# A change to a kernel

A Trainium2 kernel in Tile for eight cores. Each change is traced through the code before it is run; then its result is given, and at the end why.

## The inputs

From the reference program:

~~~python
D_MODEL = 1024
BATCH = 1
SEQ = 256
DEPTH = 2
CHUNK = 64
Q_BLOCK = 128
RMS_EPS = 1e-6
LRU_WIDTH = D_MODEL // 2
LRU_BLOCKS = 8
LRU_BLOCK_DIM = LRU_WIDTH // LRU_BLOCKS
CONV_WIDTH = 4
LRU_C = 8.0
MLSTM_WIDTH = D_MODEL // 2
MLSTM_HEADS = 4
MLSTM_HEAD_DIM = MLSTM_WIDTH // MLSTM_HEADS
AB_IN_COLS = 2 * LRU_WIDTH + 4 * MLSTM_WIDTH + 2 * MLSTM_HEADS
AB_OUT_WIDTH = LRU_WIDTH + MLSTM_WIDTH
DIFF_HEADS = 8
DIFF_V_DIM = D_MODEL // DIFF_HEADS
DIFF_QK_DIM = DIFF_V_DIM // 2
DIFF_WIDTH = DIFF_HEADS * DIFF_V_DIM
N_GROUPS = 4
EXPERTS_PER_GROUP = 8
N_EXPERTS = N_GROUPS * EXPERTS_PER_GROUP
TOP_K = 2
EXPERT_FF = D_MODEL // 2
N_AB_LAYERS = (DEPTH + 1) // 2
N_DIFF_LAYERS = DEPTH // 2
kernel_name = 'chunk_causal_hybrid_rglru_mlstm_diffattn_hmoe'
~~~

The reference program's inputs, by name, type and shape, before any split over the cores:

~~~text
x: bfloat16 [1, 256, 1024]
norm_mix_g: bfloat16 [2, 1024]
norm_ffn_g: bfloat16 [2, 1024]
ab_w_in: bfloat16 [1, 1024, 3080]
ab_w_out: bfloat16 [1, 1024, 1024]
lru_conv_w: bfloat16 [1, 4, 512]
lru_conv_b: bfloat16 [1, 512]
lru_w_r: bfloat16 [1, 8, 64, 64]
lru_b_r: bfloat16 [1, 512]
lru_w_i: bfloat16 [1, 8, 64, 64]
lru_b_i: bfloat16 [1, 512]
lru_lambda: bfloat16 [1, 512]
mlstm_b_i: bfloat16 [1, 4]
mlstm_b_f: bfloat16 [1, 4]
mlstm_norm_g: bfloat16 [1, 4, 128]
diff_w_qkv: bfloat16 [1, 1024, 3072]
diff_w_o: bfloat16 [1, 1024, 1024]
diff_lambda_q1: bfloat16 [1, 64]
diff_lambda_k1: bfloat16 [1, 64]
diff_lambda_q2: bfloat16 [1, 64]
diff_lambda_k2: bfloat16 [1, 64]
diff_norm_g: bfloat16 [1, 8, 128]
moe_w_group: bfloat16 [2, 1024, 4]
moe_b_group: bfloat16 [2, 4]
moe_w_expert: bfloat16 [2, 1024, 32]
moe_b_expert: bfloat16 [2, 32]
moe_w_up: bfloat16 [2, 32, 1024, 1024]
moe_w_down: bfloat16 [2, 32, 512, 1024]
final_norm_g: bfloat16 [1024]
~~~

## The kernel

This version passes the check below. Parts that the changes do not touch are left out, as marked.

~~~python
import math
import numpy as np
import ml_dtypes
import concourse.bass as bass
from concourse import mybir
BF = mybir.dt.bfloat16
F32 = mybir.dt.float32
I32 = mybir.dt.int32
AF = mybir.ActivationFunctionType
ALU = mybir.AluOpType
AX = mybir.AxisListType
G8 = [list(range(8))]
EPS = 1e-6
BIG = 1e30
CAP = 48
DEPTH = 5
N0, N1, N2, N3, N4, N5 = 18, 6, 31, 5, 15, 5
X3 = ("core_a", "core_b", "hbm")
X2 = ("core_a", "core_b")
def input_shard_spec():
    return {
        "ab_w_out": (None, None, X3),
# ... lines 23 to 38 left out
SHARE = {
    "xt": "b0", "o": "b0", "xn": "b1", "xg": "b1", "xnT": "b2", "ot": "b2", "ysn": "b2",
    "w_qkv": "w_all", "w_o": "w_out", "r6": "r3", "junk": "yall", "junk2": "rc",
    "t_ri": "f0", "sl0": "f0", "xap": "f1", "sl1": "f1", "th": "f2", "sl2": "f2", "av": "f3", "sl3": "f3",
    "s2": "f4", "dg": "f4", "ux": "f5", "hs": "f6", "xc": "f7", "rbc": "f7",
    "gel": "f8", "sx0": "f9", "ga": "f9", "sx1": "fa", "g2": "fa", "hqs0": "hq", "hqs1": "hq",
    "h0own": "ha", "hmoe0": "ha", "hmoe1": "ha", "hmix0": "hb", "hmix1": "hb",
    "wT": "g0", "pr0": "g0", "pT": "g1", "pr1": "g1", "qT": "g2", "q1": "g2", "kT": "g3", "k1": "g3",
    "sx2": "f9", "sx3": "fa",
}
# ... lines 49 to 51 left out
    ident = (p == f).astype(np.float32)
# ... lines 53 to 66 left out
def kernel(tc, ins, outs):
    nc = tc.nc
    out = outs[0]
    from contextlib import ExitStack
    with ExitStack() as es:
        sp = es.enter_context(tc.sbuf_pool(name="sb", bufs=1))
        wp = es.enter_context(tc.sbuf_pool(name="wts", bufs=5))
        pp = es.enter_context(tc.psum_pool(name="ps", bufs=4))
        ET = mybir.EngineType
        with tc.manual_schedule(engines={ET.PE, ET.Activation, ET.DVE, ET.SP}):
            _body(tc, nc, ins, out, sp, wp, pp)
def _body(tc, nc, ins, out, sp, wp, pp):
    def T(shape, dt, name, tag=None):
        tag = tag or name
        return sp.tile(shape, dt, name=name, tag=SHARE.get(tag, tag))
    def ps(dt=F32, tag="psb"):
        n = 512 if dt == F32 else 1024
        return pp.tile([128, n], dt, name=tag, tag=tag)
    def py(dt=F32):
        return ps(dt, "psy")
    ET = mybir.EngineType
    mm = nc.tensor.matmul
    act = nc.scalar.activation
    V = nc.vector
    ts, tt_, stt = V.tensor_scalar, V.tensor_tensor, V.scalar_tensor_tensor
# ... lines 92 to 98 left out
    LNEXP, EXPT, SILU = "natural_log_exp_and_others", "exp_and_others", "silu_and_others"
# ... lines 100 to 103 left out
    ident, tri, ones, mneg, iota = (
        cb[:, 0:128], cb[:, 128:256], cb[:, 256:384], cb[:, 384:512], cb[:, 512:512 + CAP])
# ... lines 106 to 165 left out
    def after(i, j):
        tc.add_manual_dep(i.ins, j.ins.name, mybir.DependencyInfo(
            mybir.DependencyClass.Sync, mybir.DependencyReason.DATA), reason="pace")
    def pload(dst, src):
        i = nc.sync.dma_start(out=dst, in_=src)
        if len(paced) >= DEPTH:
            after(i, paced[-DEPTH])
        paced.append(i)
        return i
    def load_pair(l, q):
        es = (2 * q, 2 * q + 1)
        for e in es:
            wup[l, e] = wp.tile([128, 8, 1024], BF, name="wup", tag="wup")
            wdn[l, e] = wp.tile([128, 4, 1024], BF, name="wdn", tag="wdn")
# ... lines 180 to 191 left out
        w_qkv.append(T([128, 8, 3, 128], BF, name="w_qkv"))
# ... lines 193 to 203 left out
    def stream(n, gate=None):
        for m, i in zip(range(n), loads):
            if m == 0 and gate is not None:
                after(i, gate)
    stream(N0)
    def warm(n):
        p = ps()
        for _ in range(n):
            mm(p[:], lhsT=ident, rhs=cb[:, 0:512], start=True, stop=True)
    one_c = T([128, 1], F32, name="one_c")
    V.memset(one_c[:], 1.0)
    eps_c = T([128, 1], F32, name="eps_c")
    V.memset(eps_c[:], EPS)
    zr = T([1, 256], F32, name="zr")
    V.memset(zr[:], 0.0)
    xap = T([128, 131], F32, name="xap")
    V.memset(xap[0:64, 0:3], 0.0)
    v1 = T([128, 2, 129], BF, name="v1")
    V.memset(v1[:, :, 128:129], 1.0)
    hts = [T([128, 4, 64], BF, name=f"ht{e}") for e in range(4)]
    for e in range(4):
        V.memset(hts[e][:], 0.0)
    PG = T([128, 2, 4, 64], BF, name="PG")
    V.memset(PG[:], 0.0)
    ssx = T([128, 2], F32, name="ssx")
    junk = T([128, 1024], BF, name="junk")
    junk2 = T([128, 1024], BF, name="junk2")
    rsx = T([128, 2], F32, name="rsx")
    xn = T([128, 2, 1024], BF, name="xn")
    act(junk[:], xt[:, 0, :], AF.Square, accum_out=ssx[:, 0:1])
    stt(junk2[:], xt[:, 1, :], 1.0, xt[:, 1, :], ALU.mult, ALU.mult, accum_out=ssx[:, 1:2])
    def rstd(dst, src, n):
        act(dst, src, AF.Ln, bias=eps_c[:], scale=1.0 / n)
        act(dst, dst, AF.Exp, scale=-0.5)
    warm(6)
    rstd(rsx[:], ssx[:], 1024)
    for a in range(2):
        ts(xn[:, a, :], xt[:, a, :], rsx[:, a:a + 1], None, ALU.mult)
    V.tensor_copy(xo[:], xt[:, :, bass.ds(pidv * 128, 128)])
    gT = T([128, 32], F32, name="gT")
    p = ps(BF)
    nc.tensor.transpose(p[:, 0:32], rowa[:], ident[0:32, 0:32])
    act(gT[:], p[:, 0:32], AF.Copy)
    cf = T([128, 384], F32, name="cf")
    act(cf[:], cb[:, 0:384], AF.Copy)
    identf, trif, onesf = cf[:, 0:128], cf[:, 128:256], cf[:, 256:384]
    xnT = T([128, 8, 256], BF, name="xnT")
    ptr = [py(BF), py(BF)]
    for a in range(2):
        for k in range(8):
            nc.tensor.transpose(ptr[k // 4][:, (k % 4) * 256 + a * 128:(k % 4) * 256 + a * 128 + 128],
                                xn[:, a, k * 128:k * 128 + 128], ident)
    for k in range(8):
        src = ptr[k // 4][:, (k % 4) * 256:(k % 4) * 256 + 256]
        if k % 2 == 0:
            act(xnT[:, k, :], src, AF.Copy, scale=gT[:, k:k + 1])
        else:
            ts(xnT[:, k, :], src, gT[:, k:k + 1], None, ALU.mult)
    pf = T([128, 9], F32, name="pf")
    p = ps(BF)
    nc.tensor.transpose(p[:, 0:9], rows[:], ident[0:9, 0:9])
    V.tensor_copy(pf[:], p[:, 0:9])
    lsl = T([128, 4], F32, name="lsl")
    ts(lsl[:, 0:1], pf[:, 1:2], 0.0, None, ALU.min)
    stt(lsl[:, 1:2], lsl[:, 0:1], 2.0, pf[:, 1:2], ALU.mult, ALU.subtract)
    act(lsl[:, 2:3], lsl[:, 1:2], AF.Exp)
    act(lsl[:, 2:3], lsl[:, 2:3], AF.Ln, bias=one_c[:])
    tt_(lsl[:, 3:4], lsl[:, 0:1], lsl[:, 2:3], ALU.subtract)
    l4 = T([128, 1], F32, name="l4")
    ts(l4[:], lsl[:, 3:4], 4.0, None, ALU.mult)
    hb = T([128, 2], F32, name="hb")
    ts(hb[:], pf[:, 2:4], 0.5, None, ALU.mult)
    p_xa, p_xa2, p_ga, p_ga2 = py(), py(), ps(), ps()
    for k in range(8):
        mm(p_xa[0:64, 3:131], lhsT=w_ag[:, k, 0, :], rhs=xnT[:, k, 0:128], start=k == 0, stop=k == 7)
        mm(p_xa2[64:128, 0:131], lhsT=w_ag[:, k, 0, :], rhs=xnT[:, k, 125:256], start=k == 0, stop=k == 7)
    p_vo = py()
    for a in range(2):
        for k in range(8):
            mm(p_vo[:, a * 256:a * 256 + 200], lhsT=xnT[:, k, a * 128:a * 128 + 128], rhs=w_vo[:, k, :],
               start=k == 0, stop=k == 7)
    for k in range(8):
        mm(p_ga[0:64, 0:128], lhsT=w_ag[:, k, 1, :], rhs=xnT[:, k, 0:128], start=k == 0, stop=k == 7)
        mm(p_ga2[64:128, 0:128], lhsT=w_ag[:, k, 1, :], rhs=xnT[:, k, 128:256], start=k == 0, stop=k == 7)
    V.tensor_copy(xap[0:64, 3:131], p_xa[0:64, 3:131])
    act(xap[64:128, 0:131], p_xa2[64:128, 0:131], AF.Copy)
    xc = T([128, 128], F32, name="xc")
    ts(xc[:], xap[:, 3:131], pf[:, 7:8], pf[:, 0:1], ALU.mult, ALU.add)
    stt(xc[:], xap[:, 0:128], pf[:, 4:5], xc[:], ALU.mult, ALU.add)
    stt(xc[:], xap[:, 1:129], pf[:, 5:6], xc[:], ALU.mult, ALU.add)
# ... lines 294 to 300 left out
        tt_(if2[:, :, s:s + 1], g8[:, :, bass.ds(hdv + 4 * s, 1)],
            mb[:, s:s + 1].unsqueeze(1).to_broadcast([128, 2, 1]), ALU.add)
    fm = T([128, 2], F32, name="fm")
    fp = T([128, 2], F32, name="fp")
    ts(fm[:], if2[:, :, 1], 0.0, None, ALU.min)
    stt(fp[:], fm[:], 2.0, if2[:, :, 1], ALU.mult, ALU.subtract)
    xcb = T([128, 128], BF, name="xcb")
    V.tensor_copy(xcb[:], xc[:])
    act(fp[:], fp[:], AF.Exp)
    act(fp[:], fp[:], AF.Ln, bias=one_c[:])
    act_set(EXPT)
    lf = T([128, 2], F32, name="lf")
    tt_(lf[:], fm[:], fp[:], ALU.subtract)
    p_ri, p_ri2 = py(), py()
    for g in range(2):
        mm(p_ri[0:64, g * 128:g * 128 + 128], lhsT=w_ri[0:64, g, :], rhs=xcb[0:64, :], start=True, stop=True)
        mm(p_ri2[64:128, g * 128:g * 128 + 128], lhsT=w_ri[64:128, g, :], rhs=xcb[64:128, :], start=True, stop=True)
    p_c = ps()
    mm(p_c[:, 0:2], lhsT=trif, rhs=lf[:], start=True, stop=False)
    mm(p_c[:, 1:2], lhsT=onesf, rhs=lf[:, 0:1], start=False, stop=True)
    ga = T([128, 128], F32, name="ga")
    act(ga[0:64, :], p_ga[0:64, 0:128], AF.Copy)
    act(ga[64:128, :], p_ga2[64:128, 0:128], AF.Copy)
    t_ri = T([128, 256], F32, name="t_ri")
    th = T([128, 128], F32, name="th")
# ... lines 326 to 329 left out
    def ri_act(g):
        for u, pr_ in ((0, p_ri), (64, p_ri2)):
            act(t_ri[u:u + 64, g * 128:g * 128 + 128], pr_[u:u + 64, g * 128:g * 128 + 128], AF.Tanh,
                bias=hb[u:u + 64, g:g + 1], scale=0.5)
# ... lines 334 to 336 left out
    ri_act(1)
    p_qk = py()
    for s in range(2):
        for k in range(8):
            mm(p_qk[:, s * 256:s * 256 + 256], lhsT=w_qk[:, k, s, :], rhs=xnT[:, k, :],
               start=k == 0, stop=k == 7)
    nG = T([128, 2], F32, name="nG")
# ... lines 344 to 349 left out
    Gc = T([128, 2], F32, name="Gc")
    ts(Gc[:], nG[:], -1.0, None, ALU.mult)
    tt_(g2[:], ga[:], ga[:], ALU.mult)
    ts(g2[:], g2[:], 0.044715, 1.0, ALU.mult, ALU.add)
    tt_(g2[:], g2[:], ga[:], ALU.mult)
    act(g2[:], g2[:], AF.Tanh, scale=0.7978845608028654)
# ... lines 356 to 363 left out
    mm(p_d[:, 0:256], lhsT=onesf[0:1, :], rhs=ncm[:], start=True, stop=False)
    mm(p_d[:, 0:128], lhsT=ident, rhs=mneg, start=False, stop=True)
    mm(p_d1[:, 0:128], lhsT=onesf[0:1, :], rhs=ncm[:, 128:256], start=True, stop=False)
    mm(p_d1[:, 0:128], lhsT=ident, rhs=mneg, start=False, stop=True)
    for a in range(2):
        mm(p_c2[:, a:a + 1], lhsT=ncm[:, a * 128:a * 128 + 128], rhs=onesf[0:1, 0:1], start=True, stop=True)
    stt(s2[:], s2[:], 1.0, th[:], ALU.add, ALU.mult)
    qT = T([128, 256], BF, name="qT")
    kT = T([128, 256], BF, name="kT")
    ts(s2[:], s2[:], -1.0, 1e-18, ALU.mult, ALU.max)
    V.tensor_copy(kT[:], p_qk[:, 256:512])
    act(qT[:], p_qk[:, 0:256], AF.Copy, scale=128.0 ** -0.5)
    act(s2[:], s2[:], AF.Ln)
    act(s2[:], s2[:], AF.Exp, scale=0.5)
    stt(ux[:], t_ri[:, 128:256], 1.0, xc[:], ALU.add, ALU.mult)
# ... lines 379 to 384 left out
    p_s = ps()
    mm(p_s[:, 0:256], lhsT=kT[:, 0:128], rhs=qT[:], start=True, stop=True)
    mm(p_s[:, 256:384], lhsT=kT[:, 128:256], rhs=qT[:, 128:256], start=True, stop=True)
    ts(fl[:], fl[:], 40.0, None, ALU.min)
    hs = T([128, 128], F32, name="hs")
    V.tensor_tensor_scan(hs[0:64, :], av[0:64, :], ux[0:64, :], 0.0, ALU.mult, ALU.add)
    act(fl[:], fl[:], AF.Exp)
    act(v1[:, :, 0:64], gv[:, :, 0:64], AF.Copy)
    act(v1[:, :, 64:128], gv[:, :, 128:192], AF.Copy)
    pT = T([128, 384], BF, name="pT")
    tt_(pT[:], wT[:], p_s[:, 0:384], ALU.mult)
    cy = T([128, 1], F32, name="cy")
    V.tensor_copy(cy[64:128, :], hs[0:64, 127:128])
    p_n = py()
    mm(p_n[:, 0:129], lhsT=pT[:, 0:128], rhs=v1[:, 0, :], start=True, stop=True)
    mm(p_n[:, 256:385], lhsT=pT[:, 128:256], rhs=v1[:, 0, :], start=True, stop=False)
    mm(p_n[:, 256:385], lhsT=pT[:, 256:384], rhs=v1[:, 1, :], start=False, stop=True)
    pn3 = p_n[:].rearrange("p (a c) -> p a c", a=2)
    V.tensor_tensor_scan(hs[64:128, :], av[64:128, :], ux[64:128, :], cy[64:128, :], ALU.mult, ALU.add)
# ... lines 404 to 410 left out
    stt(dn[:], dn[:], -1.0, dn[:], ALU.mult, ALU.max)
    og = T([128, 2, 64], F32, name="og")
    ts(og[:], t_o[:], 1.0, 0.5, ALU.add, ALU.mult)
    tt_(dn[:], dn[:], fl[:], ALU.max)
    tt_(og[:], og[:], mg_row[:].unsqueeze(1).to_broadcast([128, 2, 64]), ALU.mult)
    stt(dn[:], dn[:], EPS, dn[:], ALU.mult, ALU.mult)
    yT = T([128, 256], BF, name="yT0")
    tt_(yT[0:64, 0:128], hs[0:64, :], gel[0:64, :], ALU.mult)
    stt(dn[:], ssn[:], 1.0 / 128, dn[:], ALU.mult, ALU.add)
    tt_(yT[0:64, 128:256], hs[64:128, :], gel[64:128, :], ALU.mult)
    ts(dn[:], dn[:], 1e-18, None, ALU.max)
    act(dn[:], dn[:], AF.Ln)
    act(dn[:], dn[:], AF.Exp, scale=-0.5)
    yb = T([128, 2, 64], BF, name="yb")
    for a in range(2):
        stt(yb[:, a, :], p_n[:, a * 256:a * 256 + 64], dn[:, a:a + 1], og[:, a, :], ALU.mult, ALU.mult)
    hown = T([128, 256], F32, name="h0own")
    p = ps(BF)
    for a in range(2):
        nc.tensor.transpose(p[:, a * 128:a * 128 + 128], xo[:, a, :], ident)
    act(hown[:], p[:, 0:256], AF.Copy)
    p_y = ps(BF)
    for a in range(2):
        nc.tensor.transpose(p_y[0:64, a * 128:a * 128 + 128], yb[:, a, :], ident)
    stream(N1, act(yT[64:128, :], p_y[0:64, 0:256], AF.Copy))
    g_own = T([128, 3], F32, name="g_own")
    wrf = T([128, 2, 36], F32, name="wrf")
    for l in range(2):
        V.tensor_copy(g_own[:, l:l + 1], gT[:, bass.ds(pidv + (16 + 8 * l), 1)])
    V.tensor_copy(g_own[:, 2:3], gT[:, bass.ds(pidv + 8, 1)])
    for l in range(2):
        ts(wrf[:, l, :], wr[:, l, :], g_own[:, l:l + 1], None, ALU.mult)
    def gather(dst, src, pat, nm):
        with tc.collective(replica_groups=G8, shared_outs=[dst], sems=1, stream=nm) as cc:
            (r,) = cc.sems
            inc = cc.remote_dma_broadcast_einops(dst, src, remote_sem=r, repeat=pat)
            cc.wait_inc(r, inc, acquire=[dst])
    def alltoall(dst, src, nm):
        with tc.collective(replica_groups=G8, shared_outs=[dst], sems=1, stream=nm) as cc:
            (r,) = cc.sems
            inc = cc.remote_dma_broadcast_einops(dst, src, remote_sem=r, rearrange="R p S f -> S p R f")
            cc.wait_inc(r, inc, acquire=[dst])
    def out_proj(l, yT, w, hprev):
        yall = T([128, 8, 256], BF, name=f"yall{l}", tag="yall")
        gather(yall[:], yT[:], "R p f -> S p R f", f"y{l}")
        warm(6)
        p = ps()
        for r in range(8):
            mm(p[:, 0:256], lhsT=w[:, r, :], rhs=yall[:, r, :], start=r == 0, stop=r == 7)
        h = T([128, 256], F32, name=f"hmix{l}")
        for a in range(2):
            c = slice(a * 128, a * 128 + 128)
            tt_(h[:, c], p[:, c], hprev[:, c], ALU.add)
        return h
    def more_rounds(l, cnt, pos, rsm, gto, rcb, ysn):
        n = nc.values_load(cnt[0:1, 0:1], min_val=0, max_val=256)
        with tc.If(n > CAP):
            iow = T([128, 64], F32, name=f"iow{l}", tag="iow")
            ts(iow[:], iota64, float(CAP - 64), None, ALU.add)
            with tc.For_i(0, (256 - CAP + 63) // 64, 1):
                ts(iow[:], iow[:], 64.0, None, ALU.add)
                P = T([128, 2, 4, 64], BF, name=f"Pm{l}", tag="P")
                xg = T([128, 8, 256], BF, name=f"xgm{l}", tag="xg")
                S = T([128, 2, 256], BF, name=f"Sm{l}", tag="S")
                o = T([128, 2, 1024], BF, name=f"om{l}", tag="o")
                for a in range(2):
                    for e in range(4):
                        i = a * 4 + e
                        ts(P[:, a, e, :], iow[:], pos[:, i:i + 1], rsm[:, a, e:e + 1], ALU.is_equal, ALU.mult)
                        ts(PG[:, a, e, :], iow[:], pos[:, i:i + 1], gto[:, a, e:e + 1], ALU.is_equal, ALU.mult)
                for k in range(8):
                    p = ps()
                    for a in range(2):
                        mm(p[:, 0:256], lhsT=rcb[:, k, a * 128:a * 128 + 128],
                           rhs=P[:, a].rearrange("p e c -> p (e c)"), start=a == 0, stop=a == 1)
                    V.tensor_copy(xg[:, k, :], p[:, 0:256])
                p = ps(BF)
                for q in range(2):
                    for a in range(2):
                        nc.tensor.transpose(p[:, q * 256 + a * 128:q * 256 + a * 128 + 128],
                                            PG[:, a, 2 * q:2 * q + 2, :].rearrange("p e c -> p (e c)"), ident)
                V.tensor_copy(S[:].rearrange("p q t -> p (q t)"), p[:, 0:512])
                for q in range(2):
                    pgu = [ps(), ps()]
                    for j in range(2):
                        e = 2 * q + j
                        for hf in range(2):
                            for k in range(8):
                                mm(pgu[hf][64 * j:64 * j + 64, :], lhsT=xg[:, k, e * 64:e * 64 + 64],
                                   rhs=wup[l, e][:, k, hf * 512:hf * 512 + 512], start=k == 0, stop=k == 7)
                    htk = T([128, 512], BF, name=f"htk{l}{q}", tag="pr1")
# ... lines 502 to 507 left out
                    for k in range(4):
                        nc.tensor.transpose(p[:, k * 128:k * 128 + 128], htk[:, k * 128:k * 128 + 128], ident)
                    htT = T([128, 4, 128], BF, name=f"htT{l}{q}", tag="q1")
                    V.tensor_copy(htT[:].rearrange("p k c -> p (k c)"), p[:, 0:512])
                    for hf in range(2):
# ... lines 513 to 519 left out
                for d in range(8):
# ... lines 521 to 523 left out
                           start=q == 0, stop=q == 1)
                    tt_(ysn[:, d, :], ysn[:, d, :], p[:, 0:256], ALU.add)
            V.memset(PG[:, :, :, CAP:64], 0.0)
    def moe(l, h):
        snd = T([128, 202], F32, name=f"snd{l}", tag="snd")
        hq = T([128, 256], F32, name=f"hq{l}", tag="hq")
        hgb = T([128, 256], BF, name=f"hgb{l}", tag="hgb")
        p = ps(BF)
        p2 = ps()
        act(hq[:], h[:], AF.Square)
        ts(hgb[:], h[:], g_own[:, l:l + 1], None, ALU.mult)
        for a in range(2):
            mm(p2[:, a * 36:a * 36 + 36], lhsT=h[:, a * 128:a * 128 + 128], rhs=wrf[:, l, :],
               start=True, stop=True)
        for a in range(2):
            nc.tensor.transpose(p[:, a * 128:a * 128 + 128], hgb[:, a * 128:a * 128 + 128], ident)
        for a in range(2):
            mm(p2[:, 72 + a:73 + a], lhsT=hq[:, a * 128:a * 128 + 128], rhs=onesf[:, 0:1],
               start=True, stop=True)
        act(snd[:, 0:128].bitcast(BF), p[:, 0:256], AF.Copy)
        last = V.tensor_copy(snd[:, 128:202], p2[:, 0:74])
        stream((N2, 99)[l], last)
        rc = T([128, 8, 202], F32, name=f"rc{l}", tag="rc")
        gather(rc[:], snd[:], "R p f -> S p R f", f"h{l}")
        warm(24)
        rcb = rc[:, :, 0:128].bitcast(BF)
        L = T([128, 2, 36], F32, name=f"L{l}")
        ssl = T([128, 2], F32, name=f"ssl{l}")
        V.tensor_reduce(ssl[:], rc[:, :, 200:202].rearrange("p r f -> p f r"), AX.X, ALU.add)
        V.tensor_reduce(L[:].rearrange("p a f -> p (a f)"),
                        rc[:, :, 128:200].rearrange("p r f -> p f r"), AX.X, ALU.add)
        rs = T([128, 2], F32, name=f"rs{l}")
        rstd(rs[:], ssl[:], 1024)
# ... lines 557 to 583 left out
        rsm = T([128, 2, 4], F32, name=f"rsm{l}")
        tt_(rsm[:], mko[:], rs[:].unsqueeze(2).to_broadcast([128, 2, 4]), ALU.mult)
        warm(2)
        act(ed[:], ed[:], AF.Exp)
        act_set(SILU)
        eq = T([128, 2, 4, CAP], BF, name=f"eq{l}", tag="eq")
        P = T([128, 2, 4, CAP], BF, name=f"P{l}", tag="P")
        def place(a):
            tt_(eq[:, a], iota.unsqueeze(1).to_broadcast([128, 4, CAP]),
                p[:, a * 4:a * 4 + 4].unsqueeze(2).to_broadcast([128, 4, CAP]), ALU.is_equal)
            tt_(P[:, a], eq[:, a], rsm[:, a].unsqueeze(2).to_broadcast([128, 4, CAP]), ALU.mult)
        for a in range(2):
            place(a)
        pos = T([128, 8], F32, name=f"pos{l}")
        act(pos[:], p[:, 0:8], AF.Copy)
        xg = T([128, 8, 4 * CAP], BF, name=f"xg{l}", tag="xg")
        W4 = 4 * CAP
        pg = [py() for _ in range(4)]
        for a in range(2):
            for kk in range(4):
                for k2 in range(2):
                    mm(pg[kk][:, k2 * W4:k2 * W4 + W4], lhsT=rcb[:, 2 * kk + k2, a * 128:a * 128 + 128],
                       rhs=P[:, a].rearrange("p e c -> p (e c)"), start=a + k2 == 0, stop=a + k2 == 2)
        for kk in range(4):
            p = pg[kk]
            dst = xg[:, 2 * kk:2 * kk + 2, :].rearrange("p k c -> p (k c)")
            if kk % 2 == 0:
                act(dst, p[:, 0:2 * W4], AF.Copy)
            else:
                V.tensor_copy(dst, p[:, 0:2 * W4])
# ... lines 614 to 622 left out
        V.reciprocal(es_[:], es_[:])
        gto = T([128, 2, 4], F32, name=f"gto{l}")
        tt_(gto[:], ed[:, :, 0:4], mko[:], ALU.mult)
        tt_(gto[:], gto[:], es_[:].unsqueeze(2).to_broadcast([128, 2, 4]), ALU.mult)
        for a in range(2):
            tt_(PG[:, a, :, 0:CAP], eq[:, a], gto[:, a].unsqueeze(2).to_broadcast([128, 4, CAP]), ALU.mult)
        S = T([128, 2, 256], BF, name=f"S{l}", tag="S")
        o = T([128, 2, 1024], BF, name=f"o{l}", tag="o")
        yps = [py() for _ in range(4)]
        def y_evac(b):
            dst = ysn[:, 2 * b:2 * b + 2, :].rearrange("p a t -> p (a t)")
            if b % 2 == 0:
                return act(dst, yps[b][:], AF.Copy)
            return V.tensor_copy(dst, yps[b][:])
        def scatter(q, b):
            for d in (2 * b, 2 * b + 1):
                mm(yps[d // 2][:, (d % 2) * 256:(d % 2) * 256 + 256], lhsT=o[:, q, d * 128:d * 128 + 128],
                   rhs=S[:, q, :], start=q + d % 2 == 0, stop=q + d % 2 == 2)
        for q in range(2):
            for e in (2 * q, 2 * q + 1):
                p = ps()
                for k in range(8):
                    for f in range(8):
                        mm(p[:, f * CAP:f * CAP + CAP], lhsT=wup[l, e][:, k, f * 128:f * 128 + 128],
                           rhs=xg[:, k, e * CAP:e * CAP + CAP], start=k + f == 0, stop=k + f == 14)
                n = 4 * CAP
                sl = T([128, n], F32, name=f"sl{l}{e}", tag=f"sl{e}")
                act(sl[:], p[:, 0:n], AF.Silu)
                tt_(hts[e][:, :, 0:CAP], sl[:].rearrange("p (a c) -> p a c", a=4),
                    p[:, n:2 * n].rearrange("p (a c) -> p a c", a=4), ALU.mult)
                if e == 1:
                    pS = ps(BF)
                    for q2 in range(2):
                        for a in range(2):
                            nc.tensor.transpose(pS[:, q2 * 256 + a * 128:q2 * 256 + a * 128 + 128],
                                                PG[:, a, 2 * q2:2 * q2 + 2, :].rearrange("p e c -> p (e c)"), ident)
                    V.tensor_copy(S[:].rearrange("p q t -> p (q t)"), pS[:, 0:512])
            if q == 1:
                for b in range(4):
                    scatter(0, b)
                ysn = T([128, 8, 256], BF, name=f"ysn{l}", tag="ysn")
            for b in range(4):
# ... lines 665 to 670 left out
                if b % 2 == 0:
                    act(o[:, q, c], pd[:, 0:256], AF.Copy)
                else:
                    V.tensor_copy(o[:, q, c], pd[:, 0:256])
# ... lines 675 to 679 left out
        if l == 0:
            stream(N3, last)
        p = [py(), py()]
        tok = [slice(0, 128), slice(128, 256)]
        for a in range(2):
            if l == 0:
                mm(p[a][:, 0:128], lhsT=identf, rhs=h[:, tok[a]], start=True, stop=False)
            else:
                mm(p[a][:, 0:128], lhsT=h[:, tok[a]], rhs=identf, start=True, stop=False)
        more_rounds(l, cnt, pos, rsm, gto, rcb, ysn)
        act_set(LNEXP)
        yrc = T([128, 8, 256], BF, name=f"yrc{l}", tag="yrc")
        alltoall(yrc[:], ysn[:], f"m{l}")
        for a in range(2):
            for r in range(8):
                if l == 0:
                    mm(p[a][:, 0:128], lhsT=ident, rhs=yrc[:, r, tok[a]], start=False, stop=r == 7)
                else:
                    mm(p[a][:, 0:128], lhsT=yrc[:, r, tok[a]], rhs=ident, start=False, stop=r == 7)
        return p
    h1 = out_proj(0, yT, w_out, hown)
    li = 0.8 - 0.6 * math.exp(-0.3)
    lam = T([128, 4], F32, name="lam")
    ljunk = T([128, 64], F32, name="ljunk")
    def lam_ops():
        for i in range(2):
            stt(ljunk[:], lq[:, 2 * i, :], 1.0, lq[:, 2 * i + 1, :], ALU.mult, ALU.mult,
                accum_out=lam[:, i:i + 1])
        act(lam[:, 0:2], lam[:, 0:2], AF.Exp)
        tt_(lam[:, 2:3], lam[:, 1:2], lam[:, 0:1], ALU.subtract)
        ts(lam[:, 3:4], lam[:, 2:3], -li, None, ALU.add)
    nlam = lam[:, 3:4]
    gdn = T([128, 1], F32, name="gdn")
    p_h2 = moe(0, h1)
    s3 = T([128, 130], F32, name="s3")
    hq = T([128, 256], F32, name="hqs0")
    p = ps()
    for a in range(2):
        c = slice(a * 128, a * 128 + 128)
        act(hq[:, c], p_h2[a][:, 0:128], AF.Square)
    for a in (0, 1):
        ts(s3[:, a * 64:a * 64 + 64].bitcast(BF), p_h2[a][:, 0:128], g_own[:, 2:3], None, ALU.mult)
    for a in range(2):
        mm(p[:, a:a + 1], lhsT=hq[:, a * 128:a * 128 + 128], rhs=onesf[:, 0:1], start=True, stop=True)
    stream(N4, V.tensor_copy(s3[:, 128:130], p[:, 0:2]))
    r3 = T([128, 8, 130], F32, name="r3")
    gather(r3[:], s3[:], "R p f -> S p R f", "a1")
    h2 = T([128, 256], F32, name="hmoe0")
    for a in range(2):
        act(h2[:, a * 128:a * 128 + 128], p_h2[a][:, 0:128], AF.Copy)
    lam_ops()
    ts(gdn[:], pf[:, 8:9], 1.0 - li, None, ALU.mult)
    warm(8)
    r3b = r3[:, :, 0:128].bitcast(BF)
    wq = w_qkv[0]
    p_q, p_k, p_b, p_v = py(), py(), ps(), ps()
    def qkv_mm(p, s):
        for r in range(8):
            mm(p[:, 0:256], lhsT=wq[:, r, s, :], rhs=r3b[:, r, 0:256], start=r == 0, stop=r == 7)
    def v_mm(a):
        for r in range(8):
            mm(p_v[:, a * 128:a * 128 + 128], lhsT=r3b[:, r, a * 128:a * 128 + 128], rhs=wq[:, r, 2, :],
               start=r == 0, stop=r == 7)
    qkv_mm(p_q, 0)
    ss3 = T([128, 2], F32, name="ss3")
    V.tensor_reduce(ss3[:], r3[:, :, 128:130].rearrange("p r f -> p f r"), AX.X, ALU.add)
    rs3 = T([128, 2], F32, name="rs3")
    rstd(rs3[:], ss3[:], 1024)
    dg = T([128, 256], F32, name="dg")
    for a in range(2):
        ts(dg[:, a * 128:a * 128 + 128], identf, rs3[:, a:a + 1], None, ALU.mult)
    mm(p_b[:, 0:256], lhsT=onesf, rhs=dg[:], start=True, stop=True)
    qkv_mm(p_k, 1)
    v_mm(0)
    rbc = T([128, 256], F32, name="rbc")
    V.tensor_copy(rbc[:], p_b[:, 0:256])
    q1 = T([128, 256], BF, name="q1")
    k1 = T([128, 256], BF, name="k1")
    vv = T([128, 2, 128], BF, name="vv")
    stt(q1[:], p_q[:, 0:256], 0.125, rbc[:], ALU.mult, ALU.mult)
    tt_(k1[:], p_k[:, 0:256], rbc[:], ALU.mult)
    def vv_evac(a):
        act(vv[:, a, :], p_v[:, a * 128:a * 128 + 128], AF.Copy, scale=rs3[:, a:a + 1])
    nm = T([128, 4], F32, name="nm")
    sm = T([128, 4], F32, name="sm")
    pr = [T([128, 384], BF, name=f"pr{c}") for c in range(2)]
    prT = [T([128, 384], BF, name=f"prT{c}") for c in range(2)]
    segs = [(0, 128), (128, 256)]
    psc = [py(), py()]
    def score_bias(a):
        off, n = segs[a]
        for c in range(2):
            mm(psc[c][:, off:off + n], lhsT=ident, rhs=abias[:, off:off + n], start=a == 0, stop=False)
    def scores(a):
        off, n = segs[a]
        for c in range(2):
            mm(psc[c][:, off:off + n], lhsT=q1[64 * c:64 * c + 64, a * 128:a * 128 + 128],
               rhs=k1[64 * c:64 * c + 64, 0:n], start=False, stop=a == 1)
    def exps(a):
        off, n = segs[a]
        for c in range(2):
            i = 2 * a + c
            V.tensor_reduce(nm[:, i:i + 1], psc[c][:, off:off + n], AX.X, ALU.max, negate=True)
            act(pr[c][:, off:off + n], psc[c][:, off:off + n], AF.Exp, bias=nm[:, i:i + 1],
                accum_out=sm[:, i:i + 1])
    def prob_t(a, c, p):
        for i in (0,) if a == 0 else (1, 2):
            nc.tensor.transpose(p[:, c * 384 + i * 128:c * 384 + i * 128 + 128],
                                pr[c][:, i * 128:i * 128 + 128], ident)
    tmp = T([128, 256], F32, name="dtmp")
    oo = T([128, 256], F32, name="oo")
    osq = T([128, 128], F32, name="osq")
    on = T([128, 256], BF, name="on")
    sso = T([128, 2], F32, name="sso")
    tok = [slice(0, 128), slice(128, 256)]
    def mix_scale(a):
        V.reciprocal(sm[:, 2 * a:2 * a + 2], sm[:, 2 * a:2 * a + 2])
        ts(sm[:, 2 * a + 1:2 * a + 2], sm[:, 2 * a + 1:2 * a + 2], nlam, None, ALU.mult)
    def mix(a, p_o):
        stt(oo[:, tok[a]], p_o[:, 0:128], sm[:, 2 * a:2 * a + 1], tmp[:, tok[a]], ALU.mult, ALU.add)
        stt(osq[:], oo[:, tok[a]], 1.0, oo[:, tok[a]], ALU.mult, ALU.mult, accum_out=sso[:, a:a + 1])
    for a in range(2):
        score_bias(a)
    for a in range(2):
        scores(a)
    v_mm(1)
    exps(0)
    vv_evac(0)
    pt0 = ps(BF)
    for c in range(2):
        prob_t(0, c, pt0)
    exps(1)
    for c in range(2):
        V.tensor_copy(prT[c][:, 0:128], pt0[:, c * 384:c * 384 + 128])
    po0 = py()
    for c in range(2):
        mm(po0[:, c * 128:c * 128 + 128], lhsT=prT[c][:, 0:128], rhs=vv[:, 0, :], start=True, stop=True)
    pt1 = ps(BF)
    for c in range(2):
        prob_t(1, c, pt1)
    vv_evac(1)
    mix_scale(0)
    V.tensor_copy(prT[0][:, 128:384], pt1[:, 128:384])
    act(tmp[:, tok[0]], po0[:, 128:256], AF.Copy, scale=sm[:, 1:2])
    V.tensor_copy(prT[1][:, 128:384], pt1[:, 512:768])
    mix_scale(1)
    mix(0, po0)
    po1 = py()
    for c in range(2):
        mm(po1[:, c * 128:c * 128 + 128], lhsT=prT[c][:, 128:256], rhs=vv[:, 0, :], start=True, stop=False)
        mm(po1[:, c * 128:c * 128 + 128], lhsT=prT[c][:, 256:384], rhs=vv[:, 1, :], start=False, stop=True)
    warm(4)
    act(tmp[:, tok[1]], po1[:, 128:256], AF.Copy, scale=sm[:, 3:4])
    mix(1, po1)
    rstd(sso[:], sso[:], 128)
    for a in range(2):
        ts(on[:, tok[a]], oo[:, tok[a]], sso[:, a:a + 1], None, ALU.mult)
    p = ps(BF)
    for a in range(2):
        nc.tensor.transpose(p[:, a * 128:a * 128 + 128], on[:, a * 128:a * 128 + 128], ident)
    yT1 = T([128, 256], BF, name="yT1")
    act(yT1[:, 0:128], p[:, 0:128], AF.Copy, scale=gdn[:])
    stream(N5, ts(yT1[:, 128:256], p[:, 128:256], gdn[:], None, ALU.mult))
    h3 = out_proj(1, yT1, w_qkv[1], h2)
    p_h4 = moe(1, h3)
    s6 = T([128, 130], F32, name="s6")
    hq = T([128, 256], F32, name="hqs1")
# ... lines 847 to 857 left out
    ot = T([128, 2, 8, 128], BF, name="ot")
    ts(ot[:, 0], r6b[:, :, 0:128], ss6[:, 0:1], None, ALU.mult)
    ts(ot[:, 1], r6b[:, :, 128:256], ss6[:, 1:2], None, ALU.mult)
    nc.scalar.dma_start(out=out[0, 0:128, :], in_=ot[:, 0].rearrange("p r d -> p (r d)"))
    nc.sync.dma_start(out=out[0, 128:256, :], in_=ot[:, 1].rearrange("p r d -> p (r d)"))
~~~

## The check

Each version is built for the chip and then run in the instruction-level simulator with its race detector on. The run must end, and the outputs must be finite and agree with the reference within bounds. A version can fail by a data race, a semaphore race, a deadlock, NaN or inf, wrong values, a read of memory that it has not written, or a refusal by the build. The simulator fills memory that was never written with NaN and refuses most reads of bytes that still belong to an earlier tile. Tile gives a tile its slot at its first write; tiles of one tag take their slots in the order in which the code first writes them, while other ready work may be reordered; a deadlock over slots is found when the kernel is built.

## Change 1, to the kernel above

~~~diff
--- before.py
+++ after.py
@@ -4,6 +4,7 @@
 import concourse.bass as bass
 from concourse import mybir
 BF = mybir.dt.bfloat16
+HF = mybir.dt.float16
 F32 = mybir.dt.float32
 I32 = mybir.dt.int32
 AF = mybir.ActivationFunctionType
@@ -218,18 +219,18 @@
     V.memset(zr[:], 0.0)
     xap = T([128, 131], F32, name="xap")
     V.memset(xap[0:64, 0:3], 0.0)
-    v1 = T([128, 2, 129], BF, name="v1")
+    v1 = T([128, 2, 129], HF, name="v1")
     V.memset(v1[:, :, 128:129], 1.0)
     hts = [T([128, 4, 64], BF, name=f"ht{e}") for e in range(4)]
     for e in range(4):
         V.memset(hts[e][:], 0.0)
-    PG = T([128, 2, 4, 64], BF, name="PG")
+    PG = T([128, 2, 4, 64], HF, name="PG")
     V.memset(PG[:], 0.0)
     ssx = T([128, 2], F32, name="ssx")
     junk = T([128, 1024], BF, name="junk")
     junk2 = T([128, 1024], BF, name="junk2")
     rsx = T([128, 2], F32, name="rsx")
-    xn = T([128, 2, 1024], BF, name="xn")
+    xn = T([128, 2, 1024], HF, name="xn")
     act(junk[:], xt[:, 0, :], AF.Square, accum_out=ssx[:, 0:1])
     stt(junk2[:], xt[:, 1, :], 1.0, xt[:, 1, :], ALU.mult, ALU.mult, accum_out=ssx[:, 1:2])
     def rstd(dst, src, n):
@@ -247,8 +248,8 @@
     cf = T([128, 384], F32, name="cf")
     act(cf[:], cb[:, 0:384], AF.Copy)
     identf, trif, onesf = cf[:, 0:128], cf[:, 128:256], cf[:, 256:384]
-    xnT = T([128, 8, 256], BF, name="xnT")
-    ptr = [py(BF), py(BF)]
+    xnT = T([128, 8, 256], HF, name="xnT")
+    ptr = [py(HF), py(HF)]
     for a in range(2):
         for k in range(8):
             nc.tensor.transpose(ptr[k // 4][:, (k % 4) * 256 + a * 128:(k % 4) * 256 + a * 128 + 128],
@@ -304,7 +305,7 @@
     fp = T([128, 2], F32, name="fp")
     ts(fm[:], if2[:, :, 1], 0.0, None, ALU.min)
     stt(fp[:], fm[:], 2.0, if2[:, :, 1], ALU.mult, ALU.subtract)
-    xcb = T([128, 128], BF, name="xcb")
+    xcb = T([128, 128], HF, name="xcb")
     V.tensor_copy(xcb[:], xc[:])
     act(fp[:], fp[:], AF.Exp)
     act(fp[:], fp[:], AF.Ln, bias=one_c[:])
@@ -368,8 +369,8 @@
     for a in range(2):
         mm(p_c2[:, a:a + 1], lhsT=ncm[:, a * 128:a * 128 + 128], rhs=onesf[0:1, 0:1], start=True, stop=True)
     stt(s2[:], s2[:], 1.0, th[:], ALU.add, ALU.mult)
-    qT = T([128, 256], BF, name="qT")
-    kT = T([128, 256], BF, name="kT")
+    qT = T([128, 256], HF, name="qT")
+    kT = T([128, 256], HF, name="kT")
     ts(s2[:], s2[:], -1.0, 1e-18, ALU.mult, ALU.max)
     V.tensor_copy(kT[:], p_qk[:, 256:512])
     act(qT[:], p_qk[:, 0:256], AF.Copy, scale=128.0 ** -0.5)
@@ -391,7 +392,7 @@
     act(fl[:], fl[:], AF.Exp)
     act(v1[:, :, 0:64], gv[:, :, 0:64], AF.Copy)
     act(v1[:, :, 64:128], gv[:, :, 128:192], AF.Copy)
-    pT = T([128, 384], BF, name="pT")
+    pT = T([128, 384], HF, name="pT")
     tt_(pT[:], wT[:], p_s[:, 0:384], ALU.mult)
     cy = T([128, 1], F32, name="cy")
     V.tensor_copy(cy[64:128, :], hs[0:64, 127:128])
@@ -414,14 +415,14 @@
     tt_(dn[:], dn[:], fl[:], ALU.max)
     tt_(og[:], og[:], mg_row[:].unsqueeze(1).to_broadcast([128, 2, 64]), ALU.mult)
     stt(dn[:], dn[:], EPS, dn[:], ALU.mult, ALU.mult)
-    yT = T([128, 256], BF, name="yT0")
+    yT = T([128, 256], HF, name="yT0")
     tt_(yT[0:64, 0:128], hs[0:64, :], gel[0:64, :], ALU.mult)
     stt(dn[:], ssn[:], 1.0 / 128, dn[:], ALU.mult, ALU.add)
     tt_(yT[0:64, 128:256], hs[64:128, :], gel[64:128, :], ALU.mult)
     ts(dn[:], dn[:], 1e-18, None, ALU.max)
     act(dn[:], dn[:], AF.Ln)
     act(dn[:], dn[:], AF.Exp, scale=-0.5)
-    yb = T([128, 2, 64], BF, name="yb")
+    yb = T([128, 2, 64], HF, name="yb")
     for a in range(2):
         stt(yb[:, a, :], p_n[:, a * 256:a * 256 + 64], dn[:, a:a + 1], og[:, a, :], ALU.mult, ALU.mult)
     hown = T([128, 256], F32, name="h0own")
@@ -429,7 +430,7 @@
     for a in range(2):
         nc.tensor.transpose(p[:, a * 128:a * 128 + 128], xo[:, a, :], ident)
     act(hown[:], p[:, 0:256], AF.Copy)
-    p_y = ps(BF)
+    p_y = ps(HF)
     for a in range(2):
         nc.tensor.transpose(p_y[0:64, a * 128:a * 128 + 128], yb[:, a, :], ident)
     stream(N1, act(yT[64:128, :], p_y[0:64, 0:256], AF.Copy))
@@ -451,7 +452,7 @@
             inc = cc.remote_dma_broadcast_einops(dst, src, remote_sem=r, rearrange="R p S f -> S p R f")
             cc.wait_inc(r, inc, acquire=[dst])
     def out_proj(l, yT, w, hprev):
-        yall = T([128, 8, 256], BF, name=f"yall{l}", tag="yall")
+        yall = T([128, 8, 256], HF, name=f"yall{l}", tag="yall")
         gather(yall[:], yT[:], "R p f -> S p R f", f"y{l}")
         warm(6)
         p = ps()
@@ -469,9 +470,9 @@
             ts(iow[:], iota64, float(CAP - 64), None, ALU.add)
             with tc.For_i(0, (256 - CAP + 63) // 64, 1):
                 ts(iow[:], iow[:], 64.0, None, ALU.add)
-                P = T([128, 2, 4, 64], BF, name=f"Pm{l}", tag="P")
-                xg = T([128, 8, 256], BF, name=f"xgm{l}", tag="xg")
-                S = T([128, 2, 256], BF, name=f"Sm{l}", tag="S")
+                P = T([128, 2, 4, 64], HF, name=f"Pm{l}", tag="P")
+                xg = T([128, 8, 256], HF, name=f"xgm{l}", tag="xg")
+                S = T([128, 2, 256], HF, name=f"Sm{l}", tag="S")
                 o = T([128, 2, 1024], BF, name=f"om{l}", tag="o")
                 for a in range(2):
                     for e in range(4):
@@ -484,7 +485,7 @@
                         mm(p[:, 0:256], lhsT=rcb[:, k, a * 128:a * 128 + 128],
                            rhs=P[:, a].rearrange("p e c -> p (e c)"), start=a == 0, stop=a == 1)
                     V.tensor_copy(xg[:, k, :], p[:, 0:256])
-                p = ps(BF)
+                p = ps(HF)
                 for q in range(2):
                     for a in range(2):
                         nc.tensor.transpose(p[:, q * 256 + a * 128:q * 256 + a * 128 + 128],
@@ -527,8 +528,8 @@
     def moe(l, h):
         snd = T([128, 202], F32, name=f"snd{l}", tag="snd")
         hq = T([128, 256], F32, name=f"hq{l}", tag="hq")
-        hgb = T([128, 256], BF, name=f"hgb{l}", tag="hgb")
-        p = ps(BF)
+        hgb = T([128, 256], HF, name=f"hgb{l}", tag="hgb")
+        p = ps(HF)
         p2 = ps()
         act(hq[:], h[:], AF.Square)
         ts(hgb[:], h[:], g_own[:, l:l + 1], None, ALU.mult)
@@ -540,13 +541,13 @@
         for a in range(2):
             mm(p2[:, 72 + a:73 + a], lhsT=hq[:, a * 128:a * 128 + 128], rhs=onesf[:, 0:1],
                start=True, stop=True)
-        act(snd[:, 0:128].bitcast(BF), p[:, 0:256], AF.Copy)
+        act(snd[:, 0:128].bitcast(HF), p[:, 0:256], AF.Copy)
         last = V.tensor_copy(snd[:, 128:202], p2[:, 0:74])
         stream((N2, 99)[l], last)
         rc = T([128, 8, 202], F32, name=f"rc{l}", tag="rc")
         gather(rc[:], snd[:], "R p f -> S p R f", f"h{l}")
         warm(24)
-        rcb = rc[:, :, 0:128].bitcast(BF)
+        rcb = rc[:, :, 0:128].bitcast(HF)
         L = T([128, 2, 36], F32, name=f"L{l}")
         ssl = T([128, 2], F32, name=f"ssl{l}")
         V.tensor_reduce(ssl[:], rc[:, :, 200:202].rearrange("p r f -> p f r"), AX.X, ALU.add)
@@ -587,7 +588,7 @@
         act(ed[:], ed[:], AF.Exp)
         act_set(SILU)
         eq = T([128, 2, 4, CAP], BF, name=f"eq{l}", tag="eq")
-        P = T([128, 2, 4, CAP], BF, name=f"P{l}", tag="P")
+        P = T([128, 2, 4, CAP], HF, name=f"P{l}", tag="P")
         def place(a):
             tt_(eq[:, a], iota.unsqueeze(1).to_broadcast([128, 4, CAP]),
                 p[:, a * 4:a * 4 + 4].unsqueeze(2).to_broadcast([128, 4, CAP]), ALU.is_equal)
@@ -596,7 +597,7 @@
             place(a)
         pos = T([128, 8], F32, name=f"pos{l}")
         act(pos[:], p[:, 0:8], AF.Copy)
-        xg = T([128, 8, 4 * CAP], BF, name=f"xg{l}", tag="xg")
+        xg = T([128, 8, 4 * CAP], HF, name=f"xg{l}", tag="xg")
         W4 = 4 * CAP
         pg = [py() for _ in range(4)]
         for a in range(2):
@@ -626,7 +627,7 @@
         tt_(gto[:], gto[:], es_[:].unsqueeze(2).to_broadcast([128, 2, 4]), ALU.mult)
         for a in range(2):
             tt_(PG[:, a, :, 0:CAP], eq[:, a], gto[:, a].unsqueeze(2).to_broadcast([128, 4, CAP]), ALU.mult)
-        S = T([128, 2, 256], BF, name=f"S{l}", tag="S")
+        S = T([128, 2, 256], HF, name=f"S{l}", tag="S")
         o = T([128, 2, 1024], BF, name=f"o{l}", tag="o")
         yps = [py() for _ in range(4)]
         def y_evac(b):
@@ -651,7 +652,7 @@
                 tt_(hts[e][:, :, 0:CAP], sl[:].rearrange("p (a c) -> p a c", a=4),
                     p[:, n:2 * n].rearrange("p (a c) -> p a c", a=4), ALU.mult)
                 if e == 1:
-                    pS = ps(BF)
+                    pS = ps(HF)
                     for q2 in range(2):
                         for a in range(2):
                             nc.tensor.transpose(pS[:, q2 * 256 + a * 128:q2 * 256 + a * 128 + 128],
@@ -718,7 +719,7 @@
         c = slice(a * 128, a * 128 + 128)
         act(hq[:, c], p_h2[a][:, 0:128], AF.Square)
     for a in (0, 1):
-        ts(s3[:, a * 64:a * 64 + 64].bitcast(BF), p_h2[a][:, 0:128], g_own[:, 2:3], None, ALU.mult)
+        ts(s3[:, a * 64:a * 64 + 64].bitcast(HF), p_h2[a][:, 0:128], g_own[:, 2:3], None, ALU.mult)
     for a in range(2):
         mm(p[:, a:a + 1], lhsT=hq[:, a * 128:a * 128 + 128], rhs=onesf[:, 0:1], start=True, stop=True)
     stream(N4, V.tensor_copy(s3[:, 128:130], p[:, 0:2]))
@@ -730,7 +731,7 @@
     lam_ops()
     ts(gdn[:], pf[:, 8:9], 1.0 - li, None, ALU.mult)
     warm(8)
-    r3b = r3[:, :, 0:128].bitcast(BF)
+    r3b = r3[:, :, 0:128].bitcast(HF)
     wq = w_qkv[0]
     p_q, p_k, p_b, p_v = py(), py(), ps(), ps()
     def qkv_mm(p, s):
@@ -753,17 +754,17 @@
     v_mm(0)
     rbc = T([128, 256], F32, name="rbc")
     V.tensor_copy(rbc[:], p_b[:, 0:256])
-    q1 = T([128, 256], BF, name="q1")
-    k1 = T([128, 256], BF, name="k1")
-    vv = T([128, 2, 128], BF, name="vv")
+    q1 = T([128, 256], HF, name="q1")
+    k1 = T([128, 256], HF, name="k1")
+    vv = T([128, 2, 128], HF, name="vv")
     stt(q1[:], p_q[:, 0:256], 0.125, rbc[:], ALU.mult, ALU.mult)
     tt_(k1[:], p_k[:, 0:256], rbc[:], ALU.mult)
     def vv_evac(a):
         act(vv[:, a, :], p_v[:, a * 128:a * 128 + 128], AF.Copy, scale=rs3[:, a:a + 1])
     nm = T([128, 4], F32, name="nm")
     sm = T([128, 4], F32, name="sm")
-    pr = [T([128, 384], BF, name=f"pr{c}") for c in range(2)]
-    prT = [T([128, 384], BF, name=f"prT{c}") for c in range(2)]
+    pr = [T([128, 384], HF, name=f"pr{c}") for c in range(2)]
+    prT = [T([128, 384], HF, name=f"prT{c}") for c in range(2)]
     segs = [(0, 128), (128, 256)]
     psc = [py(), py()]
     def score_bias(a):
@@ -789,7 +790,7 @@
     tmp = T([128, 256], F32, name="dtmp")
     oo = T([128, 256], F32, name="oo")
     osq = T([128, 128], F32, name="osq")
-    on = T([128, 256], BF, name="on")
+    on = T([128, 256], HF, name="on")
     sso = T([128, 2], F32, name="sso")
     tok = [slice(0, 128), slice(128, 256)]
     def mix_scale(a):
@@ -805,7 +806,7 @@
     v_mm(1)
     exps(0)
     vv_evac(0)
-    pt0 = ps(BF)
+    pt0 = ps(HF)
     for c in range(2):
         prob_t(0, c, pt0)
     exps(1)
@@ -814,7 +815,7 @@
     po0 = py()
     for c in range(2):
         mm(po0[:, c * 128:c * 128 + 128], lhsT=prT[c][:, 0:128], rhs=vv[:, 0, :], start=True, stop=True)
-    pt1 = ps(BF)
+    pt1 = ps(HF)
     for c in range(2):
         prob_t(1, c, pt1)
     vv_evac(1)
@@ -834,10 +835,10 @@
     rstd(sso[:], sso[:], 128)
     for a in range(2):
         ts(on[:, tok[a]], oo[:, tok[a]], sso[:, a:a + 1], None, ALU.mult)
-    p = ps(BF)
+    p = ps(HF)
     for a in range(2):
         nc.tensor.transpose(p[:, a * 128:a * 128 + 128], on[:, a * 128:a * 128 + 128], ident)
-    yT1 = T([128, 256], BF, name="yT1")
+    yT1 = T([128, 256], HF, name="yT1")
     act(yT1[:, 0:128], p[:, 0:128], AF.Copy, scale=gdn[:])
     stream(N5, ts(yT1[:, 128:256], p[:, 128:256], gdn[:], None, ALU.mult))
     h3 = out_proj(1, yT1, w_qkv[1], h2)
~~~

### Trace

1. The hunks, in order.
- A new name `HF = mybir.dt.float16`.
- `v1`, `PG` and `xn` become HF; `hts`, `junk`, `junk2` stay BF.
- `xnT` and the two `ptr` PSUM tiles become HF.
- `xcb`, then `qT`, `kT`, `pT`, become HF.
- `yT`, `yb` and the PSUM tile `p_y` become HF.
- `yall` in `out_proj` becomes HF.
- In `more_rounds`: `P`, `xg`, `S` and the transpose tile `p` become HF.
- In `moe`: `hgb`, its tile `p`, the bitcast of `snd`, the bitcast `rcb`, `P`, `xg`, `S` and `pS` become HF; `eq`, `o`, `hts`, `ysn` are not touched.
- The bitcasts of `s3` and `r3b` become HF.
- `q1`, `k1`, `vv`, `pr`, `prT`, `on`, `pt0`, `pt1`, the last `p` and `yT1` become HF.
No index, tag, semaphore or instruction is added or removed.

2. Space. BF and HF are both two bytes. `ps` computes `n = 512 if dt == F32 else 1024`, so HF takes 1024 × 2 = 2048 bytes, exactly one PSUM bank; `py(HF)` goes the same way with tag `psy`. SBUF slots shared through SHARE (`xn`/`xg` on b1, `xnT`/`ot`/`ysn` on b2, `pT`/`pr1` on g1, `qT`/`q1` on g2, `kT`/`k1` on g3, `wT`/`pr0` on g0) keep every size. `junk` (BF, 1024 columns) and `yall` (HF, 8×256) share a slot only one after the other, each with its own tile. Slot order cannot shift, as no first write moves.

3. Is any bit pattern written as one 16-bit type and read as the other? Gathered data is the place for it.
- `act(snd[:, 0:128].bitcast(HF), p[:, 0:256], AF.Copy)` writes; `rcb = rc[:, :, 0:128].bitcast(HF)` reads. The float32 gather between moves bytes. Both sides changed.
- `s3[:, a * 64:a * 64 + 64].bitcast(HF)` writes 128 halves per a; `r3b = r3[:, :, 0:128].bitcast(HF)` reads 256. Both changed.
- `yT` and `yT1` are HF and `yall` is HF, for both calls of `out_proj`, so that remote DMA has equal types at its ends.
- `alltoall(yrc[:], ysn[:], ...)`: neither changed at all.
- `s6` and `r6b` are written and read in lines left out, none of which the diff touches.

4. Does each transpose have an output of its input's dtype? The Trainium skill's PSUM page says that transposes write the input dtype uncast, so a mismatched tile would be a fault.
- `xn` HF into `ptr` HF.
- `rowa`, `rows`, `xo` into `ps(BF)`: input and output both unchanged.
- `yb` HF into `p_y` HF.
- `hgb` HF into `p = ps(HF)`.
- `PG` HF into `pS` HF, and in `more_rounds` into `p = ps(HF)`.
- `htk` is BF still; its target is allocated in lines left out, unchanged.
- `pr` HF into `pt0` and `pt1` HF.
- `on` HF into the last `p`, HF.
None is left crossed.

5. The transposes write two-byte elements in pairs. In the transposes changed to HF the column starts are multiples of 128 and the runs are 128 long: `ptr` 0, 128, ... 896; `pt0` 0 and 384; `pt1` 128, 256, 512, 640. All these runs start on a four-byte boundary with even length, as before. VectorE and ScalarE only read these tiles, and a 16-bit read from PSUM is legal at any element-aligned address.

6. Mixed operands are the new thing on TensorE. `ident` stays BF while the transposed data is HF. `w_ag`, `w_vo`, `w_qk`, `w_ri`, `w_out`, `wup` and `wq` are loaded on lines partly left out and meet HF partners. In print, `wup` is BF and `xg` HF; `o` is BF and `S` HF. Is a bf16 operand next to an fp16 one refused? The Trainium skill does not say so in either direction. What it states is separate: accumulation is fp32 in PSUM. The identity's values are 0 and 1, which both types hold exactly. Nothing printed makes float32 meet 16-bit data: the float32 products use `identf`, `onesf`, `trif`, `wrf` with float32 tiles. This stays as residual risk of kind H.

7. Pairs that must share a PSUM accumulation: `score_bias` adds `ident`×`abias` (BF both), then `scores` adds `q1`×`k1` (HF both), both into the float32 `psc`. Different input types on one group leave the flags untouched: start is a == 0 of the bias, stop is a == 1 of the scores. The dtype of the operands does not alter which columns are set.

8. Range: can a value exceed 65504 in HF?
- `xn` is x times its rstd over 1024 columns, so at most 32 in magnitude.
- `xnT` multiplies that by a gain of `gT`.
- `kT`, `qT`, `xcb`, `v1` are projections of it; overflow would need gains and weights thousands of times larger than ordinary.
- `pr` is `AF.Exp` with bias `nm`, the negated maximum, so at most 1. The mask bias `abias` stays BF, and never enters HF.
- `on` is normalised over 128, at most about 11.3; `yb` likewise carries the `dn` factor from `ssn`.
- `hgb` and `s3` hold the unnormalised residual times a gain. The printed lines bound neither, yet a few layers' sums far below 65504 are the plain expectation.
- `BIG = 1e30` and `mneg` reach float32 tiles through BF matmuls only, as far as printed.

9. `pT` = `wT` × `p_s`. `wT` is computed in lines left out; `ncm` and `mneg` added into `p_d` suggest a stabilised exponential, but that is not settled here. If it is at most 1, `pT` is no larger than a score.

10. Small values: fp16 subnormals reach about 6e-8. `P` carries `rsm`, a mask times a rstd; for residuals near unit size it is near 1. `PG` carries gates; those two of a pair sum to a normalised weight, and a vanished gate adds nothing. `pr` below 6e-8 is next to entries of 1. Within normal range fp16 has ten mantissa bits against bf16's seven, so rounding improves.

11. Unwritten bytes: `V.memset(PG[:], 0.0)` still covers columns 48 to 63 that `pS` reads; `v1[:, :, 128:129]` still gets its ones, then columns 0:64 and 64:128 by two copies. `pr` gets 0:128 and 128:384 from `exps`, and `prT` gets 0:128 and 128:384 before use.

12. Low-precision sums: every `accum_out` target (`ssx`, `lam`, `sm`, `sso`) and every `tensor_reduce` output shown is F32, unchanged.

13. Weighing: no order or wait changes, so races and deadlock have no new source. Writers and readers of every changed tile agree. The riskiest new access is HF data against the BF `ident` and weights; the risk after it is the unnormalised `hgb`. The transposed outputs are matched by `ps(HF)`, and `snd`/`rcb` by the paired bitcasts. The forecast is that the version builds and agrees with the reference, with the mixed-operand rule and the input range as the doubts.

Verdict before the run: it passes the check (chance of passing: 82 in 100).

### Result

The version was refused by the build.

~~~text
AssertionError: matmul(is_transpose=True)/transpose: in_ (lhsT) has dtype dt.float16 and identity (rhs) dt.bfloat16; the identity must have in_'s dtype (the compiler back end fails NEFF generation with NCC_IBIR035 "Transpose matmult requires matching input types"); build the identity tile in in_'s dtype
~~~

## Trying a fix

The message says that a transpose has in_ of dt.float16 and an identity of dt.bfloat16, and that the two must be equal. The first such place in code order is the transpose of `xn` into `ptr`. The change made `xn` HF, while `ident` is still `cb[:, 0:128]`, whose BF type step 6 names and leaves as a doubt. The same slip stands at the transposes of `yb`, `hgb`, `PG` into `pS`, `PG` in `more_rounds`, `pr` and `on`. A repair has to supply an HF identity to these seven calls. `ident` itself must stay BF, since `rowa`, `rows`, `xo` and `htk` are transposed with it. One tile `identh`, copied from `ident` ahead of the first use, serves all seven.

~~~diff
--- before.py
+++ after.py
@@ -249,4 +249,6 @@
     act(cf[:], cb[:, 0:384], AF.Copy)
     identf, trif, onesf = cf[:, 0:128], cf[:, 128:256], cf[:, 256:384]
+    identh = T([128, 128], HF, name="identh")
+    V.tensor_copy(identh[:], ident)
     xnT = T([128, 8, 256], HF, name="xnT")
     ptr = [py(HF), py(HF)]
@@ -254,5 +256,5 @@
         for k in range(8):
             nc.tensor.transpose(ptr[k // 4][:, (k % 4) * 256 + a * 128:(k % 4) * 256 + a * 128 + 128],
-                                xn[:, a, k * 128:k * 128 + 128], ident)
+                                xn[:, a, k * 128:k * 128 + 128], identh[:])
     for k in range(8):
         src = ptr[k // 4][:, (k % 4) * 256:(k % 4) * 256 + 256]
@@ -433,5 +435,5 @@
     p_y = ps(HF)
     for a in range(2):
-        nc.tensor.transpose(p_y[0:64, a * 128:a * 128 + 128], yb[:, a, :], ident)
+        nc.tensor.transpose(p_y[0:64, a * 128:a * 128 + 128], yb[:, a, :], identh[:])
     stream(N1, act(yT[64:128, :], p_y[0:64, 0:256], AF.Copy))
     g_own = T([128, 3], F32, name="g_own")
@@ -490,5 +492,5 @@
                     for a in range(2):
                         nc.tensor.transpose(p[:, q * 256 + a * 128:q * 256 + a * 128 + 128],
-                                            PG[:, a, 2 * q:2 * q + 2, :].rearrange("p e c -> p (e c)"), ident)
+                                            PG[:, a, 2 * q:2 * q + 2, :].rearrange("p e c -> p (e c)"), identh[:])
                 V.tensor_copy(S[:].rearrange("p q t -> p (q t)"), p[:, 0:512])
                 for q in range(2):
@@ -538,5 +540,5 @@
                start=True, stop=True)
         for a in range(2):
-            nc.tensor.transpose(p[:, a * 128:a * 128 + 128], hgb[:, a * 128:a * 128 + 128], ident)
+            nc.tensor.transpose(p[:, a * 128:a * 128 + 128], hgb[:, a * 128:a * 128 + 128], identh[:])
         for a in range(2):
             mm(p2[:, 72 + a:73 + a], lhsT=hq[:, a * 128:a * 128 + 128], rhs=onesf[:, 0:1],
@@ -657,5 +659,5 @@
                         for a in range(2):
                             nc.tensor.transpose(pS[:, q2 * 256 + a * 128:q2 * 256 + a * 128 + 128],
-                                                PG[:, a, 2 * q2:2 * q2 + 2, :].rearrange("p e c -> p (e c)"), ident)
+                                                PG[:, a, 2 * q2:2 * q2 + 2, :].rearrange("p e c -> p (e c)"), identh[:])
                     V.tensor_copy(S[:].rearrange("p q t -> p (q t)"), pS[:, 0:512])
             if q == 1:
@@ -787,5 +789,5 @@
         for i in (0,) if a == 0 else (1, 2):
             nc.tensor.transpose(p[:, c * 384 + i * 128:c * 384 + i * 128 + 128],
-                                pr[c][:, i * 128:i * 128 + 128], ident)
+                                pr[c][:, i * 128:i * 128 + 128], identh[:])
     tmp = T([128, 256], F32, name="dtmp")
     oo = T([128, 256], F32, name="oo")
@@ -838,5 +840,5 @@
     p = ps(HF)
     for a in range(2):
-        nc.tensor.transpose(p[:, a * 128:a * 128 + 128], on[:, a * 128:a * 128 + 128], ident)
+        nc.tensor.transpose(p[:, a * 128:a * 128 + 128], on[:, a * 128:a * 128 + 128], identh[:])
     yT1 = T([128, 256], HF, name="yT1")
     act(yT1[:, 0:128], p[:, 0:128], AF.Copy, scale=gdn[:])
~~~

Each printed HF transpose now gets an HF identity, and 0 and 1 are exact in both types. The new tile needs 256 more bytes in each partition of SBUF, and the space left cannot be totalled from the printed lines. The build stopped at a transpose, so a refusal of plain matmuls that mix BF weights with HF data could still be hidden, as could an HF transpose in a left-out line. These weigh less than the cure. Chance of passing: 83 in 100.

The patched version passed the check.

The run confirms that the build accepts the seven transposes with `identh`, and values agree in the simulator; the patched version was not run on a chip. The patch cures the fault and keeps the whole change, for one more tile and one copy. The printed lines show no other place to mend. "`ident` itself must stay BF" rests for `htk` on its printed BF type. For `rowa`, `rows` and `xo`, whose allocations are left out, it follows from the message: it gives `ident` as bfloat16, and the kernel that passes transposes them with `ident`.

## Why change 1 failed

A transpose on TensorE is a matmul with the data as one operand and an identity as the other, as the Trainium skill's tensor engine page describes it. The message adds the rule that decides the case: the identity must have the dtype of the data. In the passing kernel the printed sources of these transposes were BF, like `ident`, and that protected the same lines.

On a chip. The build refuses this version, so no program exists and nothing reaches a chip.

The trace in hindsight. Step 6 came nearest: "`ident` stays BF while the transposed data is HF". It merged the transposes with ordinary matmuls and left kind H as residual risk. That 0 and 1 are exact in both types concerns values, not whether the operands are legal. On ordinary matmuls the doubt did not come true: `wup` in BF meets `xg` in HF in the patched version, which passes.

Step 4 compared each transpose's input only with its output tile and ended "None is left crossed", never listing the third operand. Step 13 then called HF data against `ident` the riskiest access and kept the mixed-operand rule as a doubt, but the match it offered for the transposes was `ps(HF)`, which concerns outputs. Its forecast that the version builds was false.

The printed code held the pair: `xn` became HF, the same call ends in `ident`, and no printed line makes an HF identity, whereas float32 work has its own `identf`.

Step 8 also overreached in saying that `BIG` reaches float32 tiles through BF matmuls: the printed lines show only its definition. Step 3 places the reads of `r6b` in lines left out, but two of them are printed, in the writes of `ot`; this has no part in the refusal. The transpose starts of step 5 recount correctly.

To carry over. When a change alters the dtype of a tile that is transposed on TensorE, compare three dtypes at every such call: source, PSUM output and identity. A plain matmul with mixed 16-bit operands may build where a transpose with the same mix is refused.
